# A change to a kernel

A Trainium2 kernel in raw Bass. Each change is traced through the code before it is run; then its result is given, and at the end why.

## The inputs

From the reference program:

~~~python
D_MODEL = 1024
BATCH = 1
SEQ = 256
DEPTH = 2
GRID_W = 64
CTX_LEN = 256
N_DIFF_HEADS = 6
DIFF_HEAD_DIM = 64
DIFF_V_DIM = 2 * DIFF_HEAD_DIM
N_FOURIER_GROUPS = 4
FOURIER_GROUP_DIM = 64
ATTN_QK_W = N_DIFF_HEADS * 2 * DIFF_HEAD_DIM
ATTN_V_W = N_DIFF_HEADS * DIFF_V_DIM
FOURIER_W = N_FOURIER_GROUPS * FOURIER_GROUP_DIM
EVEN_IN_W = 2 * ATTN_QK_W + ATTN_V_W + FOURIER_W
EVEN_MIX_W = ATTN_V_W + FOURIER_W
CONV_K = 3
N_EXPERTS = 16
EC_CAPACITY_FACTOR = 2
D_EXPERT = 1024
ROPE_BASE = 10000.0
Q_BLOCK = 128
EPS = 1e-6
N_EVEN = (DEPTH + 1) // 2
N_ODD = DEPTH // 2
DEPTH_2 = 1
N_MEM = 256
MIX_WIDTH = D_MODEL
M_HEADS = 4
M_WIDTH = MIX_WIDTH // 2
M_DV = M_WIDTH // M_HEADS
M_DK = M_DV // 2
CONV_K_2 = 4
CHUNK = 64
F_BIAS_LO = 3.0
F_BIAS_HI = 6.0
A_HEADS = 4
A_DV = 128
A_WIDTH = A_HEADS * A_DV
Q_LORA = 256
KV_LORA = 128
NOPE_DIM = 128
ROPE_DIM = 64
A_QK = NOPE_DIM + ROPE_DIM
ROPE_THETA = 10000.0
IN_COLS = sum(IN_SPLITS)
X_HEADS = 4
X_HD = 128
def setup_inputs(seed=0):
    out = dict(first_inputs(seed))
    for name, value in second_inputs(seed + 1).items():
        if name != "x":
            out[name + "_2"] = value
    return out
def setup_inputs(seed=0):
    import zlib
    import numpy as np
    out = dict(_drawn_inputs(seed))
    spreads = {}
    factors = {'norm_mix': 3.496,
     'norm_ffn': 4.217,
     'attn_q_norm': 8.0,
     'attn_k_norm': 8.0,
     'lam_k1': 4.058,
     'lam_q2': 4.459,
     'lam_k2': 6.682,
     'attn_subln': 5.81,
     'norm_mix_g_2': 2.934,
     'conv_b_2': 5.713,
     'b_igate_2': 197.112,
     'm_out_g_2': 29.011,
     'cq_norm_g_2': 7.738,
     'ckv_norm_g_2': 4.293,
     'qk_norm_q_2': 6.693,
     'qk_norm_k_2': 7.789,
     'a_out_g_2': 18.761,
     'norm_x_g_2': 8.0,
     'norm_mem_g_2': 8.0,
     'xq_norm_g_2': 8.0,
     'xk_norm_g_2': 8.0,
     'norm_ffn_g_2': 13.04}
    for name, (base, spread) in spreads.items():
        noise = np.random.default_rng([zlib.crc32(name.encode()), seed]).standard_normal(out[name].shape)
        drawn = base * np.exp(spread * noise) if base else spread * noise
        out[name] = __import__('jax').numpy.asarray(drawn.astype(out[name].dtype))
    for name, factor in factors.items():
        out[name] = (out[name] * factor).astype(out[name].dtype)
    return out
~~~

## The kernel

This version passes the check below. Parts that the changes do not touch are left out, as marked.

~~~python
from contextlib import ExitStack
import numpy as np
import concourse.bass as bass
from concourse import mybir
ALU = mybir.AluOpType
ACT = mybir.ActivationFunctionType
AX = mybir.AxisListType.X
F32 = mybir.dt.float32
F32R = mybir.dt.float32r
I32 = mybir.dt.int32
P = 128
D = 1024
SEQ = 256
TT = SEQ // P
KD = D // P
# ... lines 16 to 19 left out
SLOTS = 12
# ... lines 21 to 63 left out
    step = (np.arange(0, 64, 2, dtype=np.float32) / np.float32(64)).astype(np.float32)
# ... lines 65 to 82 left out
    def give(self, ins):
        self.given += 1
        ins.then_inc(self.sem, 1)
        return self.given
    def take(self, eng, n=1):
        self.taken[eng.engine] = self.taken.get(eng.engine, 0) + n
        eng.wait_ge(self.sem, self.taken[eng.engine])
# ... lines 90 to 93 left out
CONV_ORDER = [(_part, _u) for _part in ("conv_c", "conv_u", "conv_b", "out1") for _u in range(4)]
SPLIT_ORDER = (CONV_ORDER, FF_ORDER)
def weight_units(w):
# ... lines 97 to 117 left out
    first = len(units)
# ... lines 119 to 147 left out
def build(nc, w, out):
    ctx = ExitStack()
    with ctx:
        def sb(name, shape, dt=F32):
            return ctx.enter_context(nc.sbuf_tensor(name, shape, dt))
        def sem(name):
            return ctx.enter_context(nc.semaphore(name))
        with nc.sbuf_tensor("ring_split", [P, SLOTS, UNIT], F32R) as ring_split:
# ... lines 156 to 159 left out
        xn = sb("xn", [P, TT, D])
        with nc.sbuf_tensor("hT_split", [P, KD, SEQ], F32R) as hT_split:
            pass
        hT = sb("hT", [P, KD, SEQ])
# ... lines 164 to 175 left out
        with nc.sbuf_tensor("scratch_split", [P, 13824], F32R) as scratch_split:
            pass
        scratch = sb("scratch", [P, 13824])
        def carve(base, kb, *shape, parts=P):
            n = int(np.prod(shape))
            at = int(kb * 256)
            v = base[0:parts, at:at + n]
            if len(shape) == 1:
                return v
            names = "abcd"[:len(shape)]
            return v.rearrange(f"p ({' '.join(names)}) -> p {' '.join(names)}",
                               **{c: s for c, s in zip(names, shape)})
        S = scratch[:, :]
# ... lines 189 to 200 left out
        ident = tab("ident")
# ... lines 202 to 218 left out
        ctx_n = carve(S, 18, TT, D)
        ctx_raw = carve(S, 10, TT, D)
# ... lines 221 to 231 left out
        part0 = carve(S, 32, TT, D)
# ... lines 233 to 247 left out
        xT = [carve(S, 8, KD, SEQ), hT]
# ... lines 249 to 254 left out
        vm, og = carve(S, 9, TT, 4, 129), carve(S, 14, TT, 512)
        cq, ckv = carve(S, 18, TT, 256), carve(S, 20, TT, 128)
        kr = carve(S, 21, TT, 64)
        gate_cols = carve(S, 21.5, TT, 8)
        cqT, ckvT = carve(S, 22, 2, SEQ), carve(S, 24, 1, SEQ)
        qa, kv = carve(S, 25, TT, 768), carve(S, 31, TT, 1024)
        qmT, kmT = carve(S, 39, 2, SEQ), carve(S, 43, 2, SEQ)
        kaT, qaT = carve(S, 47, 4, SEQ), carve(XN, 0, 4, SEQ)
# ... lines 263 to 268 stand in the diff
        trig = tab("cos", 2, TT, 32)
        trig_t = tab("sin", 2, TT, 32)
        kxT, qx = carve(S, 32, 4, SEQ), carve(S, 36, TT, 512)
        qxT, ox, oxT = carve(S, 40, 4, SEQ), carve(S, 48, TT, 512), carve(S, 44, 4, SEQ)
        SR = scratch_split[:, :]
        h_hi, h_lo = carve(SR, 8, KD, SEQ), carve(SR, 16, KD, SEQ)
        h1_hi, h1_lo = carve(SR, 34, KD, SEQ), carve(SR, 42, KD, SEQ)
        zg_hi, zg_lo = carve(SR, 0, KD, SEQ), carve(SR, 8, KD, SEQ)
        hid = carve(S, 0, 2, 2, SEQ)
        hid_hi, hid_lo = carve(SR, 24, 2, 2, SEQ), carve(SR, 28, 2, 2, SEQ)
        banks = [ctx.enter_context(nc.psum_tensor(f"bank{b}", [P, 512], F32)) for b in range(8)]
# ... lines 280 to 282 left out
        full = [sem(f"full{b}") for b in range(8)]
        free = [sem(f"free{b}") for b in range(8)]
        loads = {n: sem(f"load_{n}") for n in ("table", "ident", "x", "ctx", "rows", "cond", "ada", "ada0.1", "ada0.2", "trig", "late", "ada1.0", "ada1.1", "ada1.2", "small", "mem", "qk_maps")}
# ... lines 286 to 288 left out
        def sig(name):
            if name not in signals:
                signals[name] = Signal(sem(name))
            return signals[name]
        place, turns, nxt, ada_open = {}, [0] * 8, [0], [True]
        def tile(pe, name, bank=None):
            if bank is None:
                if nxt[0] % 8 == 7 and ada_open[0]:
                    nxt[0] += 1
                bank = nxt[0] % 8
                nxt[0] += 1
            if turns[bank]:
                pe.wait_ge(free[bank], turns[bank])
            turns[bank] += 1
            assert name not in place, name
            place[name] = (bank, turns[bank])
            return banks[bank]
        def done(name, ins):
            ins.then_inc(full[place[name][0]], 1)
        def product(eng, name):
            b, n = place[name]
            eng.wait_ge(full[b], n)
            return banks[b]
        def copied(eng, name):
            b, n = place[name]
            eng.wait_ge(free[b], n)
        def empty(eng, name, ins):
            b, n = place[name]
            ins.then_inc(free[b], 1)
            eng.wait_ge(free[b], n)
        units = weight_units(w)
        seat, n_unit = {}, 0
# ... lines 321 to 350 left out
        w_parts = [[[ring_split[:, (base[1 + p] + at + i) % SLOTS, :] for i in (a, a + 1)] for a in (0, 2)]
                   for p, at in enumerate((TAIL, 0))]
        unit_parts_read = ({}, {})
        in0_hi = [ring_split[:, TAIL + i, :].rearrange("p (k n) -> p k n", k=KD) for i in range(2)]
        x_hi, c_hi = (ring_split[:, TAIL + i, :].rearrange("p (k s) -> p k s", k=KD) for i in (2, 3))
        x_lo, c_lo = hT_split[:, :, :], carve(scratch_split[:, :], 44, KD, SEQ)
        in0_read = {}
        def in0_lo(u):
            return ring_split[:, seating(seat[("in0", u)])[0], :].rearrange("p (k n) -> p k n", k=KD)
        release = {}
        def expert_unit(l, e, s):
# ... lines 362 to 364 left out
            q, filled = seats[seat[f"moe{l}"] + i][:2]
            return ring[:, q, :], landed[q], e * 16 + 16 * (filled - (1 if i >= TAIL and not isinstance(e, int) else 0))
        def slot(pe, key, *shape):
            q, filled, _ = seating(seat[key])
# ... lines 369 to 372 left out
        def unit_done(key, ins):
            reads[0] += 1
            ins.then_inc(unit_read, 1)
            release[seat[key]] = (unit_read, reads[0])
        def unit_done_with(key, name):
            b, n = place[name]
            release[seat[key]] = (full[b], n)
# ... lines 380 to 388 left out
        def pair_cols(k):
            return slice(256 * (k // 2) + k % 2, 256 * (k // 2) + 256, 2)
        def pe_turn_rows(pe, name, src, n=KD, paired=False):
            for b in range(n // 2):
                T = tile(pe, f"{name}.{b}")
                for i in range(4):
                    k, t = 2 * b + i // 2, i % 2
                    cols = pair_cols(k) if paired else slice(k * P, (k + 1) * P)
                    mm = nc.tensor.transpose(T[:, i * P:(i + 1) * P], src[:, t, cols], ident)
                done(f"{name}.{b}", mm)
        def pe_turn_part(pe, name, u):
            T = tile(pe, f"{name}.{u}")
            for i in range(4):
                k = 2 * u + i // 2
                mm = nc.tensor.transpose(T[:, i * P:(i + 1) * P], x[:, i % 2, k * P:(k + 1) * P], ident)
            done(f"{name}.{u}", mm)
        def pe_natural(pe, key, name, lhs, kk, width, last=True, ks=None, need=None, bank=None):
            ks = ks or range(kk)
            W = slot(pe, key, kk, width)
            T = tile(pe, name, bank=bank)
            for t in range(TT):
                for k in ks:
                    if need and t == 0 and k % 2 == 0:
                        copied(pe, f"{need}.{(k - ks[0]) // 2}")
                    mm = nc.tensor.matmul(T[:, t * 256:t * 256 + width], lhs[:, k, t * P:(t + 1) * P],
                                          W[:, k, :], start=(k == ks[0]), stop=(k == ks[-1]))
# ... lines 415 to 422 stand in the diff
                        sig(parts).take(pe)
                    for i, (ht, wt) in enumerate(((h[0], hi), (h[0], lo), (h[1], hi))):
                        mm = nc.tensor.matmul(T[:, t * 256:t * 256 + 256], ht[:, k, t * P:(t + 1) * P],
                                              wt[:, k, :], start=(k + i == 0), stop=(k == KD - 1 and i == 2))
            done(name, mm)
            in0_read[u] = (full[place[name][0]], place[name][1])
            release[seat[("in0", u)]] = in0_read[u]
# ... lines 430 to 440 left out
        def pe_ada(pe, l, ch, u):
            name = f"ada{l}.{ch // 2}"
            if ch % 2 == 0 and u == 0:
                tile(pe, name, bank=7)
            T, c0 = banks[7], (ch % 2) * 256
            W = slot(pe, (f"ada{l}.{ch}", u), 2, D)
# ... lines 447 to 456 left out
        def pe_ada_cols(pe, l, n):
# ... lines 458 to 460 left out
            for i in range(4):
                ch, b = 3 * n + i // 2, i % 2
                cols = slice(b, 256, 2) if n == 1 else slice(b * P, (b + 1) * P)
                mm = nc.tensor.transpose(T[:, i * P:(i + 1) * P], ada_rows[l][ch // 2][:, ch % 2, cols], ident)
            done(f"adaT{l}.{n}", mm)
        def pe_gate(pe, l, ch, at=(None, None)):
            for n in range(2):
                T = tile(pe, f"gate{l}.{ch}.{n}", bank=at[n])
                for j in range(2):
                    mm = nc.tensor.matmul(T[:, j * 256:j * 256 + 256], pick_ada[:, 2 * n + j, :],
                                          ada_rows[l][ch // 2][:, ch % 2, :], start=True, stop=True)
                done(f"gate{l}.{ch}.{n}", mm)
        def pe_attend(pe, name, n_it, keys, score, value, lag=1):
# ... lines 474 to 477 left out
            def turn(i):
# ... lines 479 to 481 left out
                for b in range(keys(i)):
                    mm = nc.tensor.transpose(T[:, b * P:(b + 1) * P], e[:, b * P:(b + 1) * P], ident)
# ... lines 484 to 494 left out
                if 1 <= i <= n_it:
                    turn(i - 1)
                if i >= 2:
                    weigh(i - 2)
        dc = TABLE["dft_cos"][0] / 256.0
        att_sc, att_e, att_eT = carve(TB, dc, 2, SEQ), carve(TB, dc + 2, 2, SEQ), carve(S, 52, 2, SEQ)
        def pe_split_unit(pe, p, n):
# ... lines 502 to 514 stand in the diff
            done(name, mm)
            b, c = place[name]
            unit_parts_read[p][n] = (full[b], c)
        def pe_natural_split(pe, p, n, name, h, bank=None):
            hi, lo = pe_split_unit(pe, p, n)
            T = tile(pe, name, bank=bank)
            for t in range(TT):
                for k in range(KD):
                    if n == CONV_ORDER.index(("out1", 0)) and t == 0 and k % 2 == 0:
                        sig("zg_split").take(pe)
                    for i, (ht, wt) in enumerate(((h[0], hi), (h[0], lo), (h[1], hi))):
                        mm = nc.tensor.matmul(T[:, t * 256:t * 256 + 256], ht[:, k, t * P:(t + 1) * P],
                                              wt[:, k, :], start=(k + i == 0), stop=(k == KD - 1 and i == 2))
            done(name, mm)
            b, c = place[name]
            unit_parts_read[p][n] = (full[b], c)
# ... lines 531 to 537 left out
        def pe_router_turn(pe, l, u):
            sig("x_ready").take(pe)
            T = tile(pe, f"xT{l}.{u}", bank=4 + u % 2)
            for i in range(4):
                mm = nc.tensor.transpose(T[:, i * P:(i + 1) * P], x[:, i % 2, pair_cols(2 * u + i // 2)], ident)
            done(f"xT{l}.{u}", mm)
        def pe_router_logits(pe, l, u):
            if u == 0:
                tile(pe, f"lgp{l}", bank=0)
                sig("router_scaled").take(pe)
            copied(pe, f"xT{l}.{u}")
            for k in (2 * u, 2 * u + 1):
                j = k % 4
                mm = nc.tensor.matmul(banks[0][32 * j:32 * j + 32, 0:SEQ], router[:, l, k, :], xT[l][:, k, :],
# ... lines 552 to 554 left out
        def pe_moe(pe, l):
            copied(pe, f"lgp{l}")
            T = tile(pe, f"lgn{l}", bank=1)
# ... lines 558 to 562 left out
            T = tile(pe, f"affT{l}", bank=0)
            for t in range(TT):
                mm = nc.tensor.transpose(T[0:16, t * P:(t + 1) * P], aff[:, t, :], ident)
# ... lines 566 to 579 left out
            for b in range(4):
                if turns[b]:
                    pe.wait_ge(free[b], turns[b])
# ... lines 583 to 585 left out
            def expert(e):
# ... lines 587 to 621 left out
                for j in range(4):
                    W, there_sem, count = expert_unit(l, e, 8 + j)
                    pe.wait_ge(there_sem, count)
                    for b in range(2):
                        for g in range(4):
                            mm = nc.tensor.matmul(
                                Y[32 * g:32 * g + 32, 0:256], actT[:, b, 32 * j:32 * j + 32],
                                W[:, b * D + g * 256:b * D + (g + 1) * 256],
# ... lines 630 to 633 left out
                for t in range(TT):
                    for g in range(4):
                        mm = nc.tensor.matmul(banks[4 + g][:, t * 256:(t + 1) * 256],
                                              comb[32 * g:32 * g + 32, t * P:(t + 1) * P],
                                              y_s[32 * g:32 * g + 32, :], start=False, stop=False,
                                              skip_group_check=True)
# ... lines 640 to 645 left out
        def pe_turn_rows_after(pe, name, src=None, paired=False):
            sig("xn_ready").take(pe)
            sig("xn2_ready").take(pe)
            pe_turn_rows(pe, name, xn if src is None else src, paired=paired)
# ... lines 650 to 655 left out
        def _(pe):
            pe.wait_ge(loads["ident"], 16)
            pe.wait_ge(loads["cond"], 32)
            T = tile(pe, "cond")
            done("cond", nc.tensor.transpose(T[:, 0:16], cond_rows[:, :], ident[0:16, 0:16]))
            copied(pe, "cond")
            for ch in (0, 1):
                for u in range(4):
                    pe_ada(pe, 0, ch, u)
                if ch == 0:
                    pe_turn_rows_after(pe, "nx")
            pe.wait_ge(loads["rows"], 16 * (len(ROWS) + 1))
            T = tile(pe, "vec")
            nc.tensor.transpose(T[:, 0:NROWS], vec_rows[0:NROWS, :], ident[0:NROWS, 0:NROWS])
            for a in range(2):
                mm = nc.tensor.transpose(T[:, P + 8 * a:P + 8 * a + 8], ffn_rows[:, a::2], ident[0:8, 0:8])
            done("vec", mm)
            pe_ada_cols(pe, 0, 0)
# ... lines 674 to 681 stand in the diff
                    if u < 8:
                        pe_ada(pe, 0, 2 + i // 4, i % 4)
                    else:
                        pe_ada(pe, 1, 0, i - 16)
                if u in (7, 8):
                    sig("rope_ready").take(pe, 4 if u == 7 else 2)
                for i in {7: (2, 3), 8: (4, 5, 0, 1)}.get(u, ()):
                    src = q0[:, i, :] if i < 2 else k0[:, i - 2, :]
                    for g in range(2):
                        T = tile(pe, f"qkT{i}.{g}")
                        for h in range(3):
                            mm = nc.tensor.transpose(T[:, h * P:(h + 1) * P],
                                                     src[:, (3 * g + h) * P:(3 * g + h + 1) * P], ident)
# ... lines 695 to 725 left out
            def turn0(i):
                sig("diff_ready").take(pe)
                T = tile(pe, f"aT{i}")
                for b in range(4):
                    mm = nc.tensor.transpose(T[:, b * P:(b + 1) * P], probs0[:, i % 2, 0, b * P:(b + 1) * P], ident)
# ... lines 731 to 741 left out
            for i in range(2 * HD + 2):
# ... lines 743 to 746 left out
                elif i == 5:
                    pe_ada_cols(pe, 0, 1)
                    pe_gate(pe, 0, 2)
# ... lines 750 to 763 left out
            for u in range(4):
                pe_natural(pe, ("out0", u), f"out0f.{u}", hT, KD, 256, last=False, ks=range(HD, KD))
# ... lines 766 to 768 left out
            for u in range(4):
                pe_natural(pe, ("out0", u), f"out0.{u}", hT, KD, 256, ks=range(HD), need="o0T" if u == 0 else None,
                           bank=2 + u % 2)
                if u >= 1:
                    pe_router_turn(pe, 0, u - 1)
                if u >= 2:
                    pe_router_logits(pe, 0, u - 2)
            for u in range(4):
                pe_ada(pe, 1, 5, u)
            ada_open[0] = False
            pe_router_logits(pe, 0, 2)
# ... lines 780 to 790 stand in the diff
                else:
                    pe_natural_split(pe, 0, n, f"out1.{u}", (zg_hi, zg_lo), bank=2 + u % 2)
                    if u >= 1:
                        pe_router_turn(pe, 1, u - 1)
                    if u >= 2:
                        pe_router_logits(pe, 1, u - 2)
            pe_router_logits(pe, 1, 2)
# ... lines 798 to 803 left out
            pe_turned(pe, ("in2", 0), "in2.0", hT, KD, need="n2")
            sig("r2_ready").take(pe)
            T = tile(pe, "rbc")
            for t in range(TT):
                mm = nc.tensor.matmul(T[:, t * P:(t + 1) * P], rs2[:, t:t + 1].to_broadcast([P, P]), ident,
                                      start=True, stop=True)
            done("rbc", mm)
            pe_turned(pe, ("in2", 1), "in2.1", hT, KD)
            pe_turn_rows_after(pe, "nm", mem_n)
            for u in range(2, 8):
                pe_natural(pe, ("in2", u), f"in2.{u}", hT, KD, 256 if u < 7 else 200)
            sig("gate_cols").take(pe)
            T = tile(pe, "in2.8")
            for g in range(2):
                for t in range(TT):
                    mm = nc.tensor.transpose(T[0:4, g * SEQ + t * P:g * SEQ + (t + 1) * P],
                                             gate_cols[:, t, 4 * g:4 * g + 4], ident)
# ... lines 821 to 826 left out
            for i, r in enumerate((3, 1)):
                for t in range(TT):
                    mm = nc.tensor.transpose(T[:, 8 * i + 4 * t:8 * i + 4 * t + 4],
                                             g_rows[:, r, t * P:(t + 1) * P], ident[0:4, 0:4])
# ... lines 831 to 879 left out
            for j in range(2):
                pair = [tile(pe, f"ms{2 * j + b}") for b in range(2)]
# ... lines 882 to 971 left out
            for n, (name, u) in enumerate(FF_ORDER):
                if name == "ff1":
                    pe_turned_split(pe, 1, n, f"ff1.{u}", (h_hi, h_lo), bank=u % 4)
                else:
                    sig("w_split").take(pe)
                    release[seat[(name, u)]] = (sig("w_split").sem, sig("w_split").taken[pe.engine])
                    hi, lo = (z[n % 2].rearrange("p (a n) -> p a n", a=2) for z in w_parts[1])
# ... lines 979 to 992 left out
        ss = stat(12)
# ... lines 994 to 997 left out
        first = stat(4)
        pieces = stat(8).rearrange("p (t n) -> p t n", t=2)
# ... lines 1000 to 1008 left out
        ATT = {"b": (lambda i: i % 2 + 1, oa), "c": (lambda i: 2, ox)}
# ... lines 1010 to 1012 left out
        def modulation(l, sub):
            c = (2 * l, 1, 2 * l)[sub]
            return lambda k: (gain[:, l, sub, k:k + 1], ada_col[:, c, 2 * (sub // 2), k:k + 1])
# ... lines 1016 to 1018 left out
        def _(v):
            V = nc.vector
            def step(ins):
                v_step.give(ins)
                v.wait_ge(v_step.sem, v_step.given)
            def give(name, ins):
                sig(name).give(ins)
                v.wait_ge(sig(name).sem, sig(name).given)
            def bc(ap, shape):
                return ap.to_broadcast(shape)
            def rms(stats, parts, last=None):
                for a, n, width in parts:
                    ins = V.tensor_scalar(stats[:, a:a + n], stats[:, a:a + n], 1.0 / width, EPS, ALU.mult, ALU.add)
                    if (a, n, width) != parts[-1]:
                        step(ins)
                give("mean_ready", ins)
                sig("root_ready").take(v)
                tot = sum(n for _, n, _ in parts)
                ins = V.reciprocal(stats[:, 0:tot], stats[:, 0:tot])
                if last is None:
                    step(ins)
                else:
                    give(last, ins)
            def norm_rows(src, dst, stats=ss, parts=None):
                sig("squares_ready").take(v)
                if parts:
                    step(V.tensor_reduce(stats[:, 0:2], pieces[:, :, 0:parts], AX, ALU.add))
                rms(stats, [(0, 2, D)], "scale_ready")
                give("xn_ready", V.tensor_scalar(dst[:, 0, :], src[:, 0, :], stats[:, 0:1], None, ALU.mult))
            def turned(name, dst, mod, tiles, k0=0):
                for b in tiles:
                    T = product(v, f"{name}.{b}")
                    for i in range(2):
                        k = k0 + 2 * b + i
                        g, s = mod(k)
                        ins = V.tensor_scalar(dst[:, k, :], T[:, i * SEQ:(i + 1) * SEQ], g, s, ALU.mult,
                                              *(() if s is None else (ALU.add,)))
                    empty(v, f"{name}.{b}", ins)
# ... lines 1057 to 1085 left out
            def ada_cols(l, n):
# ... lines 1087 to 1092 left out
                for c, sub in (((0, 0), (1, 1)) if n == 0 and l == 0 else ((0, 2 * n),)):
                    out_, scale = gain[:, l, sub, :], ada_col[:, 2 * l + c, 2 * n + 1, :]
                    own = vcol("norm_mix", 8 * l, 8)
                    if n == 1:
                        out_, scale = (z.rearrange("p (u a) -> p a u", a=2) for z in (out_, scale))
# ... lines 1098 to 1142 left out
            def moe(l):
# ... lines 1144 to 1175 left out
                def take(e, n):
                    rank = bc(tab("rank").unsqueeze(1), [P, n, CAP])
                    for t in range(TT):
                        ins = V.tensor_tensor(take_p[:, t, e:e + n, :],
                                              bc(order_n[:, t, e:e + n].unsqueeze(2), [P, n, CAP]), rank, ALU.is_equal)
                        if t == 0:
                            step(ins)
                    return ins
# ... lines 1184 to 1187 left out
                def expert(e):
                    first = isinstance(e, int) and l == 0
# ... lines 1190 to 1219 left out
                    V.tensor_copy(comb, banks[1][:, 256:512]).then_inc(comb_ready, 1)
# ... lines 1221 to 1224 left out
                    V.tensor_tensor(act_s, banks[0][:, 256:512], silu_s, ALU.mult).then_inc(act_ready, 1)
                    v.wait_ge(MOE_READ, e * 12 + (12 * e0 + 12))
                    V.tensor_tensor(y_s, banks[3][:, 0:256], gate[:, 0:256], ALU.mult).then_inc(y_ready, 1)
# ... lines 1228 to 1230 left out
                for b in range(4):
# ... lines 1232 to 1234 left out
                    ins.then_inc(free[place[f"moe_acc{l}.{b}"][0]], 1)
                for b in range(4):
                    copied(v, f"moe_acc{l}.{b}")
            def split_rows(name, h, hi, lo):
                for i in range(2):
                    half = slice(4 * i, 4 * i + 4)
# ... lines 1241 to 1250 left out
                give("in0_split", V.tensor_tensor(in0_lo(u), W, in0_hi[u % 2], ALU.subtract))
            def rest_of_weights(p, n):
                q, filled, _ = seating(seat[SPLIT_ORDER[p][n]])
                hi, lo = w_parts[p]
# ... lines 1255 to 1271 left out
            for u in range(9):
# ... lines 1273 to 1279 left out
                dst = (q0, k0, v0)[u // 3]
# ... lines 1281 to 1310 left out
            def diff_max(i):
                for m in range(2):
                    T = product(v, f"a{i}.{m}")
                    step(V.tensor_reduce(nm[:, i % 2, m:m + 1], T[:, :], AX, ALU.max))
                give("diff_max", V.tensor_scalar(nm[:, i % 2, :], nm[:, i % 2, :], -0.125, None, ALU.mult))
            def diff_weights(i):
# ... lines 1317 to 1319 left out
                step(V.reciprocal(first[:, i % 4:i % 4 + 1], s_[:, 0:1]))
# ... lines 1321 to 1325 left out
            def diff_out(i):
                h, t = i // 2, i % 2
                T = product(v, f"ao{i}")
                empty(v, f"ao{i}", V.tensor_scalar(o0[:, t, h * P:(h + 1) * P], T[:, 0:P],
                                                   first[:, i % 4:i % 4 + 1], None, ALU.mult))
# ... lines 1331 to 1346 left out
            for t in range(TT):
                o3 = o0[:, t, :].rearrange("p (h d) -> p h d", d=P)
                group_norm(o3, HD, P, tmp_a.rearrange("p (h d) -> p h d", d=P), ss, 0)
                rms(ss, [(0, HD, P)])
                ins = V.tensor_tensor(o3, o3, bc(ss[:, 0:HD].unsqueeze(2), [P, HD, P]), ALU.mult)
                if t == 0:
                    step(ins)
            give("o0_ready", ins)
            turned("o0T", hT, lambda k: (subln, None), (0, 2))
# ... lines 1356 to 1369 stand in the diff
            scaled_router(1)
            V.memset(cu[:, :, 0:1], 0.0)
            step(V.memset(cu[:, :, SEQ + 1:SEQ + 2], 0.0))
            def taps(u):
                sig("first_tap").take(v)
                for k in (2 * u, 2 * u + 1):
                    for i in (1, 2):
# ... lines 1377 to 1379 left out
            for u in range(4):
# ... lines 1381 to 1384 left out
                sig("cu_ready").give(V.tensor_copy(st[:, 254:255], ident[:, 0:1]))
# ... lines 1386 to 1389 left out
            for u in range(4):
# ... lines 1391 to 1393 left out
                give("zg_split", V.tensor_tensor(zg_lo[:, 2 * u:2 * u + 2, :], zg[:, 2 * u:2 * u + 2, :],
                                                 zg_hi[:, 2 * u:2 * u + 2, :], ALU.subtract))
# ... lines 1396 to 1399 left out
            turned("n2", hT, plain("norm_mix_g_2"), (2, 3))
            sig("squares_ready").take(v)
            step(V.tensor_reduce(rs2, pieces[:, :, 0:2], AX, ALU.add))
            rms(rs2, [(0, 2, D)], "r2_ready")
# ... lines 1404 to 1566 left out
            def attend(name):
                keys, dst = ATT[name]
# ... lines 1569 to 1635 left out
                    give("h4_split", V.tensor_copy(st[:, 249:250], ident[:, 0:1]))
# ... lines 1637 to 1644 left out
            for n, (name, u) in enumerate(FF_ORDER):
# ... lines 1646 to 1652 left out
                if name == "ff1":
                    sig("hid_hi").take(v)
                    give("hid_split", V.tensor_tensor(hid_lo[:, u % 2, :, :], hid[:, u % 2, :, :],
                                                      hid_hi[:, u % 2, :, :], ALU.subtract))
# ... lines 1657 to 1663 left out
        def _(s):
            A = nc.scalar
            def step(ins):
                s_step.give(ins)
                s.wait_ge(s_step.sem, s_step.given)
            def squares(src, junk, stats=ss):
                for t in range(TT):
                    ins = A.activation(junk[:, t, :], src[:, t, :], ACT.Square, accum_out=stats[:, t:t + 1])
                sig("squares_ready").give(ins)
                scaled(src, junk, stats)
            def scaled(src, dst, stats):
                roots(stats, 2)
                sig("scale_ready").take(s)
                sig("xn2_ready").give(A.activation(dst[:, 1, :], src[:, 1, :], ACT.Copy, scale=stats[:, 1:2]))
            def load_table(func):
                A.activation(st[:, 250:251], ident[:, 0:1], func)
            def squares_of_x(parts, updated=None, turns=None):
                load_table(ACT.Sqrt)
                for i in range(4):
                    if turns is not None and i >= 2:
                        T = product(s, f"xT{turns}.{i - 2}")
                        empty(s, f"xT{turns}.{i - 2}", A.copy(
                            xT[turns][:, 2 * i - 4:2 * i - 2, :].rearrange("p k s -> p (k s)"), T[:, :]))
# ... lines 1687 to 1689 left out
                        copied(s, f"{updated}.{i}")
                        copied(s, f"{updated}.{i + 1}")
                    n = D // parts
                    for t, c in ([(0, i), (1, i)] if parts == 4 else [(i % 2, i // 2)]):
                        ins = A.activation(xn[:, t, c * n:(c + 1) * n], x[:, t, c * n:(c + 1) * n], ACT.Square,
                                           accum_out=pieces[:, t, c:c + 1])
                sig("squares_ready").give(ins)
# ... lines 1697 to 1703 stand in the diff
            def turned(name, dst, mod, tiles, k0=0):
                for b in tiles:
                    T = product(s, f"{name}.{b}")
                    for i in range(2):
                        k = k0 + 2 * b + i
                        g, sh = mod(k)
                        src = T[:, i * SEQ:(i + 1) * SEQ]
                        if sh is None:
                            ins = A.activation(dst[:, k, :], src, ACT.Copy, scale=g)
                        else:
                            ins = A.activation(dst[:, k, :], src, ACT.Identity, bias=sh, scale=g)
                    empty(s, f"{name}.{b}", ins)
            def gate_out(l, ch):
                for n in range(2):
                    T = product(s, f"gate{l}.{ch}.{n}")
                    empty(s, f"gate{l}.{ch}.{n}", A.copy(gate[:, n * 512:(n + 1) * 512], T[:, :]))
            def moe(l):
                squares_of_x(4, turns=l)
# ... lines 1722 to 1724 left out
                for b in range(4):
                    bank, n = place[f"moe_acc{l}.{b}"]
                    s.wait_ge(free[bank], n - 1)
                    A.activation(banks[bank][:, :], table[:, 0:512], ACT.Copy, scale=0.0).then_inc(full[bank], 1)
                T = product(s, f"gate{l}.5")
                empty(s, f"gate{l}.5", A.copy(gate[:, 0:256], T[:, 0:256]))
                load_table(ACT.Silu)
                e0 = NEXP * l
                def expert(e):
                    first = isinstance(e, int) and l == 0
                    s.wait_ge(gathered, e + (e0 + 1))
                    A.copy(xg_s, banks[2][:, 0:256]).then_inc(rows_copied, 1)
                    s.wait_ge(MOE_READ, e * 12 + (12 * e0 + 8))
                    if not first:
                        s.wait_ge(act_ready, e + e0)
                    A.activation(silu_s, banks[0][:, 0:256], ACT.Silu).then_inc(silu_ready, 1)
                    s.wait_ge(act_turned, e + (e0 + 1))
                    A.copy(actT.rearrange("p b c -> p (b c)"), banks[1][:, 0:256]).then_inc(actT_ready, 1)
# ... lines 1743 to 1745 left out
            def round_weights(p, n):
                if n >= 2:
                    s.wait_ge(*unit_parts_read[p][n - 2])
                q, filled, _ = seating(seat[SPLIT_ORDER[p][n]])
                s.wait_ge(landed[q], 16 * filled)
                sig("w_hi").give(A.copy(w_parts[p][0][n % 2], ring[:, q, :]))
            s.dma_start(cond_rows[0:8, :], w["c"].rearrange("a (k p) -> (a k) p", p=P)).then_inc(loads["cond"], 16)
            s.dma_start(cond_rows[8:16, :], w["c_ctx"].rearrange("(k p) -> k p", p=P)).then_inc(loads["cond"], 16)
            s.dma_start(ident, w["constants"][:, 0:P]).then_inc(loads["ident"], 16)
# ... lines 1755 to 1763 left out
            def rounded_rows(name, h, hi):
                for i in range(2):
                    half = slice(4 * i, 4 * i + 4)
# ... lines 1767 to 1769 left out
            def round_in0(u):
                if u >= 2:
                    s.wait_ge(*in0_read[u - 2])
# ... lines 1773 to 1806 left out
            def heads_turned(rows):
                for i in rows:
                    for g in range(2):
                        T = product(s, f"qkT{i}.{g}")[:, 0:384].rearrange("p (h s) -> p h s", h=3)
                        dst, t = (q0T, i) if i < 2 else (k0T, i - 2)
                        empty(s, f"qkT{i}.{g}", A.copy(dst[:, 3 * g:3 * g + 3, t * P:(t + 1) * P], T))
            for u in range(6, 9):
                T = product(s, f"in0c.{u}")[:, :].rearrange("p (t n) -> p t n", t=2)
                c = (u % 3) * 256
                if u == 8:
                    roots(ss, 12)
                empty(s, f"in0c.{u}", A.copy(v0[:, 2:4, c:c + 256], T))
                if u < 8:
                    round_in0(u + 2)
                    roots(ss, 12)
# ... lines 1822 to 1824 left out
            empty(s, "in0.9", A.copy(f0, T))
            nm, es = (z.rearrange("p (b m) -> p b m", b=2) for z in (nmax, esum))
            for i in range(2 * HD + 1):
                if i < 2 * HD:
# ... lines 1829 to 1831 left out
                    for m in range(2):
                        T = product(s, f"a{i}.{m}")
                        empty(s, f"a{i}.{m}", A.activation(probs0[:, i % 2, m, :], T[:, :], ACT.Exp,
                                                           bias=nm[:, i % 2, m:m + 1], scale=0.125,
                                                           accum_out=es[:, i % 2, m:m + 1]))
                if i >= 1:
# ... lines 1838 to 1841 left out
                    empty(s, f"aT{n}", A.copy(w0T[:, n % 2, :, :].rearrange("p b c -> p (b c)"), T[:, :]))
                if i == 2:
                    T = product(s, "dft1")
                    empty(s, "dft1", A.copy(spec[:, 1, :, :].rearrange("p b s -> p (b s)"), T[:, :]))
                if i == 4:
                    T = product(s, "fourier")
                    empty(s, "fourier", A.copy(hT[:, 6:8, :].rearrange("p k s -> p (k s)"), T[:, :]))
                if i == 6:
                    gate_out(0, 2)
            sig("gain_ready").take(s, 2)
            def part_out(name, u, dst):
                T = product(s, f"{name}.{u}")[:, :].rearrange("p (t n) -> p t n", t=2)
                empty(s, f"{name}.{u}", A.copy(dst[:, :, u * 256:(u + 1) * 256], T))
            roots(ss, HD)
            part_out("out0f", 0, part0)
            part_out("out0f", 1, part0)
            roots(ss, HD)
            part_out("out0f", 2, part0)
            part_out("out0f", 3, part0)
            turned("o0T", hT, lambda k: (subln, None), (1,))
            moe(0)
# ... lines 1863 to 1879 stand in the diff
                round_weights(0, n + 2)
                if part == "conv_u":
                    sig("cu_ready").take(s)
                    for k in (2 * u, 2 * u + 1):
                        ins = A.activation(zc[:, k, :], cu[:, k, 0:SEQ], ACT.Copy, scale=vcol("conv_w", k))
                    sig("first_tap").give(ins)
            moe(1)
            def piece_squares(quarters, n):
                for i in quarters:
                    for t in range(TT):
                        ins = A.activation(xn[:, t, i * n:(i + 1) * n], x[:, t, i * n:(i + 1) * n], ACT.Square,
                                           accum_out=pieces[:, t, i:i + 1])
                return ins
            load_table(ACT.Sqrt)
            turned("n2", hT, plain("norm_mix_g_2"), (0, 1))
            for b in range(4):
                copied(s, f"moe_acc1.{b}")
            sig("squares_ready").give(piece_squares(range(2), 512))
            roots(rs2, 2)
# ... lines 1899 to 1903 left out
            turned("nm", memT, plain("norm_mem_g_2"), (1, 3))
            sig("r2_ready").take(s)
            for u in (4, 5):
                T = product(s, f"in2.{u}")[:, :].rearrange("p (t n) -> p t n", t=2)
                for t in range(TT):
                    ins = A.activation(og[:, t, (u - 4) * 256:(u - 3) * 256], T[:, t, :], ACT.Sigmoid, scale=rs2[:, t:t + 1])
                empty(s, f"in2.{u}", ins)
            sig("absf_ready").take(s)
            step(A.activation(g_rows2[:, 1, :], g_rows2[:, 0, :], ACT.Exp, scale=-1.0))
            sig("softplus_ready").give(A.activation(g_rows2[:, 2, :], g_rows2[:, 1, :], ACT.Ln, bias=1.0))
            def keys_values(u):
                T = product(s, f"kvx.{u}")[:, :].rearrange("p (t n) -> p t n", t=2)
                dst, c = (kx, vx)[u // 2], (u % 2) * 256
                empty(s, f"kvx.{u}", A.copy(dst[:, :, c:c + 256], T))
            keys_values(0)
            copied(s, "gcol")
            step(A.activation(emj, acol[:, 8:16], ACT.Exp, scale=-1.0))
            sig("decay_in").take(s)
            roots(ss, 6)
            for h in range(4):
                for t in range(TT):
                    ins = A.activation(decay[:, h, t, :], decay[:, h, t, :], ACT.Exp,
                                       bias=acol[:, 4 * t + h:4 * t + h + 1])
# ... lines 1927 to 1929 left out
            empty(s, "ckvT", A.activation(ckvT[:, 0, :], T[:, 0:SEQ], ACT.Copy, scale=vcol("ckv_norm_g_2")))
# ... lines 1931 to 1956 left out
            def attend(name):
                keys, _ = ATT[name]
                for i in range(9):
                    if i < 8:
# ... lines 1961 to 1965 left out
                        ins = A.activation(att_e[:, i % 2, 0:n], src, ACT.Exp, bias=amax[:, i % 2:i % 2 + 1],
                                           scale=SC2["b"] if name == "b" else score_scale(i),
# ... lines 1968 to 2002 left out
            for b in range(4):
                T = product(s, f"n4.{b}")
                for i in range(2):
                    k = 2 * b + i
                    ins = A.activation(h_hi[:, k, :], T[:, i * SEQ:(i + 1) * SEQ], ACT.Copy,
                                       scale=vcol("norm_ffn_g_2", k))
# ... lines 2009 to 2011 left out
            for n, (name, u) in enumerate(FF_ORDER):
# ... lines 2013 to 2020 left out
                if name == "ff1":
                    copied(s, f"ff1.{u}")
                    if u >= 2:
                        s.wait_ge(*unit_parts_read[1][FF_ORDER.index(("ff2", u - 2))])
                    sig("hid_hi").give(A.copy(hid_hi[:, u % 2, :, :], hid[:, u % 2, :, :]))
        @block.gpsimd
        def _(g):
# ... lines 2028 to 2049 left out
            for dst, src in small:
                g.dma_start(dst, src, allow_slow_non_contiguous=True).then_inc(loads["small"], 16)
            product(g, "in0c.4")
            for dst, src in late:
                g.dma_start(dst, src, allow_slow_non_contiguous=True).then_inc(loads["late"], 16)
# ... lines 2055 to 2065 left out
        def _(sp):
            def room(g):
# ... lines 2068 to 2070 left out
                if before is not None:
                    sp.wait_ge(*release[before])
            for item in units:
                if item in ("moe0", "moe1"):
# ... lines 2075 to 2077 left out
                    def load_expert(e, s):
                        rows = mats[s // 4][e, (s % 4) * 256:(s % 4 + 1) * 256, :] if isinstance(e, int) else \
                            mats[s // 4][e][(s % 4) * 256:(s % 4 + 1) * 256, :]
                        dst, there_sem, _ = expert_unit(l, e, s)
                        sp.dma_start(dst, rows.rearrange("(p a) n -> p (a n)", a=2)).then_inc(there_sem, 16)
                    left = (("ao11", "o0T.2", "out0.3", "lgp0"), ("conv_b.3", "out1.3", "out1.3", "lgp1"))[l]
                    turn_of = ({4: (0, 1), 8: (2,), SLOTS: (3,)}, {TAIL: (0,), SLOTS: (1, 2, 3)})[l]
                    for s in range(SLOTS + 1):
# ... lines 2086 to 2091 left out
                        if l == 0 and s < SLOTS - TAIL:
                            sp.wait_ge(*in0_read[9 if s < 3 else 8])
                        if l == 1 and s >= TAIL:
                            sp.wait_ge(*unit_parts_read[0][len(CONV_ORDER) - 1])
# ... lines 2096 to 2108 left out
                    if l == 1:
                        sp.wait_ge(*release[g0 + SLOTS * (NEXP - 1)])
# ... lines 2111 to 2135 left out
TAIL = 8
# ... lines 2137 to 2165 left out
~~~

## The check

Each version is built for the chip and then run in the instruction-level simulator with its race detector on. The run must end, and the outputs must be finite and agree with the reference within bounds. A version can fail by a data race, a semaphore race, a deadlock, NaN or inf, wrong values, a read of memory that it has not written, or a refusal by the build. The simulator fills memory that was never written with NaN and refuses most reads of bytes that still belong to an earlier tile.

## Change 1, to the kernel above

~~~diff
--- before.py
+++ after.py
@@ -263,6 +263,7 @@
         qrT, krT = carve(GT, 0, 4, SEQ, parts=64), carve(S, 51, SEQ, parts=64)
         hm, oa = carve(S, 0, TT, 512), carve(S, 4, TT, 512)
         rbc = carve(S, 41, SEQ)
+        diag = carve(S, 33, TT, P)
         g_rows = carve(TB, TABLE["dft_cos"][0] / 256.0, 4, SEQ, parts=4)
         g_rows2 = carve(S, 24, 4, SEQ, parts=4)
         sq_t = carve(S, 20, 2, 512)
@@ -415,8 +416,31 @@
             done(name, mm)
             if last:
                 unit_done_with(key, name)
+        def pe_in0_first(pe, T, h, hi, lo):
+            def run(ht, wt, ks, first=False, last=False):
+                for t in range(TT):
+                    for k in ks:
+                        mm = nc.tensor.matmul(T[:, t * 256:t * 256 + 256], ht[:, k, t * P:(t + 1) * P], wt[:, k, :],
+                                              start=(first and k == 0), stop=(last and k == KD - 1), skip_group_check=True)
+                return mm
+            sig("in0_hi").take(pe)
+            for half in range(2):
+                sig("in0_rows_hi").take(pe)
+                run(h[0], hi, range(4 * half, 4 * half + 4), first=True)
+            sig("in0_split").take(pe)
+            run(h[0], lo, range(KD))
+            for half in range(2):
+                sig("x_split").take(pe)
+                mm = run(h[1], hi, range(4 * half, 4 * half + 4), last=True)
+            done("in0.0", mm)
+            in0_read[0] = (full[place["in0.0"][0]], place["in0.0"][1])
+            release[seat[("in0", 0)]] = in0_read[0]
         def pe_in0(pe, u, name, h, parts=None):
             T, hi, lo = tile(pe, name), in0_hi[u % 2], in0_lo(u)
+            if name == "in0.0":
+                pe_in0_first(pe, T, h, hi, lo)
+                return
+            sig("in0_split").take(pe) if name == f"in0.{u}" else None
             for t in range(TT):
                 for k in range(KD):
                     if parts and t == 0 and k % 4 == 0:
@@ -502,13 +526,35 @@
             sig("w_split").take(pe)
             release[seat[SPLIT_ORDER[p][n]]] = (sig("w_split").sem, sig("w_split").taken[pe.engine])
             return [z[n % 2].rearrange("p (k n) -> p k n", k=KD) for z in w_parts[p]]
+        def pe_split_first(pe, p, name, h, bank):
+            T = tile(pe, name, bank=bank)
+            hi, lo = (z[0].rearrange("p (k n) -> p k n", k=KD) for z in w_parts[p])
+            def run(wt, ht, ks, first=False, last=False):
+                for m in range(2):
+                    for k in ks:
+                        mm = nc.tensor.matmul(T[:, m * SEQ:(m + 1) * SEQ], wt[:, k, m * P:(m + 1) * P], ht[:, k, :],
+                                              start=(first and k == 0), stop=(last and k == KD - 1), skip_group_check=True)
+                return mm
+            sig("w_hi").take(pe, (1, len(CONV_ORDER))[p])
+            for b in range(4):
+                sig(("h1_hi", "h4_hi")[p]).take(pe)
+                run(hi, h[0], (2 * b, 2 * b + 1), first=True)
+            pe_split_unit(pe, p, 0)
+            run(lo, h[0], range(KD))
+            for b in range(4):
+                sig(("h_split", "h4_split")[p]).take(pe)
+                mm = run(hi, h[1], (2 * b, 2 * b + 1), last=True)
+            done(name, mm)
+            b, c = place[name]
+            unit_parts_read[p][0] = (full[b], c)
         def pe_turned_split(pe, p, n, name, h, bank=None):
+            if n == 0:
+                pe_split_first(pe, p, name, h, bank)
+                return
             hi, lo = pe_split_unit(pe, p, n)
             T = tile(pe, name, bank=bank)
             for m in range(2):
                 for k in range(KD):
-                    if n == 0 and m == 0 and k % (4, 2)[p] == 0:
-                        sig(("h_split", "h4_split")[p]).take(pe)
                     for i, (wt, ht) in enumerate(((hi, h[0]), (hi, h[1]), (lo, h[0]))):
                         mm = nc.tensor.matmul(T[:, m * SEQ:(m + 1) * SEQ], wt[:, k, m * P:(m + 1) * P],
                                               ht[:, k, :], start=(k + i == 0), stop=(k == KD - 1 and i == 2))
@@ -674,8 +720,7 @@
             for u in range(10):
                 if u == 2:
                     pe_turn_rows_after(pe, "nc", ctx_n)
-                sig("in0_split").take(pe)
-                pe_in0(pe, u, f"in0.{u}", (x_hi, x_lo), "x_split" if u == 0 else None)
+                pe_in0(pe, u, f"in0.{u}", (x_hi, x_lo))
                 if 3 <= u < 9:
                     pe_in0(pe, u, f"in0c.{u}", (c_hi, c_lo), "c_split" if u == 3 else None)
                 for i in (2 * u, 2 * u + 1):
@@ -780,11 +825,18 @@
             pe_router_turn(pe, 0, 3)
             pe_router_logits(pe, 0, 3)
             pe_moe(pe, 0)
-            pe_gate(pe, 1, 2)
             pe_ada_cols(pe, 1, 1)
-            pe_turn_rows_after(pe, "n1")
+            sig("diag_ready").take(pe)
+            for b in range(4):
+                T = tile(pe, f"n1.{b}")
+                for i in range(4):
+                    k = 2 * b + i // 2
+                    mm = nc.tensor.matmul(T[:, i * P:(i + 1) * P], x[:, i % 2, k * P:(k + 1) * P], diag[:, i % 2, :],
+                                          start=True, stop=True)
+                done(f"n1.{b}", mm)
             for n, (part, u) in enumerate(CONV_ORDER):
                 if n == 4:
+                    pe_gate(pe, 1, 2)
                     pe_router_bias(pe, 1)
                 if part != "out1":
                     pe_turned_split(pe, 0, n, f"{part}.{u}", (h1_hi, h1_lo))
@@ -1356,14 +1408,27 @@
             scaled_router(0)
             residual("out0", 4, ["gate0.2.0", "gate0.2.1"], "x_ready", (part0, "out0f"))
             moe(0)
-            norm_rows(x, xn, ss, 2)
+            sig("squares_ready").take(v)
+            step(V.tensor_reduce(ss[:, 0:2], pieces[:, :, 0:2], AX, ALU.add))
+            rms(ss, [(0, 2, D)])
+            for t in range(TT):
+                ins = V.tensor_scalar(diag[:, t, :], ident, ss[:, t:t + 1], None, ALU.mult)
+            give("diag_ready", ins)
             ada_cols(1, 1)
+            for b in range(2):
+                T = product(v, f"n1.{b}")
+                for i in range(2):
+                    k = 2 * b + i
+                    g, sh = modulation(1, 0)(k)
+                    ins = V.tensor_scalar(hT[:, k, :], T[:, i * SEQ:(i + 1) * SEQ], g, sh, ALU.mult, ALU.add)
+                sig("h1_hi").take(v)
+                empty(v, f"n1.{b}", ins)
             rest_of_weights(0, 0)
-            turned("n1", hT, modulation(1, 0), (0, 2))
-            for half in (slice(0, 4), slice(4, 8)):
-                copied(v, f"n1.{half.start // 2 + 1}")
-                sig("h_hi").take(v)
-                give("h_split", V.tensor_tensor(h1_lo[:, half, :], hT[:, half, :], h1_hi[:, half, :], ALU.subtract))
+            sig("h1_hi").take(v, 2)
+            for b in range(4):
+                pair = slice(2 * b, 2 * b + 2)
+                copied(v, f"n1.{b}")
+                give("h_split", V.tensor_tensor(h1_lo[:, pair, :], hT[:, pair, :], h1_hi[:, pair, :], ALU.subtract))
             rest_of_weights(0, 1)
             for n in range(4):
                 rest_of_weights(0, n + 2)
@@ -1697,7 +1762,10 @@
                 if turns is not None:
                     T = product(s, f"xT{turns}.2")
                     empty(s, f"xT{turns}.2", A.copy(xT[turns][:, 4:6, :].rearrange("p k s -> p (k s)"), T[:, :]))
-                scaled(x, xn, ss)
+                roots(ss, 2)
+                if turns is not None:
+                    sig("scale_ready").take(s)
+                    sig("xn2_ready").give(A.activation(xn[:, 1, :], x[:, 1, :], ACT.Copy, scale=ss[:, 1:2]))
             def roots(stats, n):
                 sig("mean_ready").take(s)
                 sig("root_ready").give(A.activation(stats[:, 0:n], stats[:, 0:n], ACT.Sqrt))
@@ -1863,17 +1931,25 @@
             squares_of_x(2, "moe_acc0")
             s.wait_ge(MOE_READ, 12 * NEXP)
             round_weights(0, 0)
-            gate_out(1, 2)
             sig("gain_ready").take(s)
-            for half in (slice(0, 4), slice(4, 8)):
-                turned("n1", hT, modulation(1, 0), (half.start // 2 + 1,))
-                copied(s, f"n1.{half.start // 2}")
-                sig("h_hi").give(A.copy(h1_hi[:, half, :], hT[:, half, :]))
+            def chunk(dst, b, i):
+                g, sh = modulation(1, 0)(2 * b + i)
+                T = banks[place[f"n1.{b}"][0]]
+                return A.activation(dst[:, 2 * b + i, :], T[:, i * SEQ:(i + 1) * SEQ], ACT.Identity, bias=sh, scale=g)
+            for b in range(4):
+                product(s, f"n1.{b}")
+                chunk(h1_hi, b, 0)
+                sig("h1_hi").give(chunk(h1_hi, b, 1))
+            for b in (2, 3):
+                chunk(hT, b, 0)
+                empty(s, f"n1.{b}", chunk(hT, b, 1))
             round_weights(0, 1)
             for n, (part, u) in enumerate(CONV_ORDER[:14]):
                 if part == "conv_c":
                     T = product(s, f"conv_c.{u}")
                     empty(s, f"conv_c.{u}", A.copy(cgT[:, 2 * u:2 * u + 2, :].rearrange("p k s -> p (k s)"), T[:, :]))
+                    if u == 3:
+                        gate_out(1, 2)
                 if part == "conv_b":
                     copied(s, f"conv_b.{u}")
                     sig("zg_hi").give(A.copy(zg_hi[:, 2 * u:2 * u + 2, :], zg[:, 2 * u:2 * u + 2, :]))
~~~

### Trace

1. The hunks in order:
   - `diag = carve(S, 33, TT, P)`: a new view of 256 floats, scratch KB 33 to 34.
   - `pe_in0_first`: in0.0 becomes three passes (hi·hi, hi·lo, lo·hi) in one bank, taking `in0_hi`, `in0_rows_hi`, `in0_split` and `x_split`.
   - `pe_split_first`: the same form for unit 0 of both split orders, taking `w_hi`, `h1_hi`/`h4_hi`, `w_split` and `h_split`/`h4_split`.
   - PE loop: the `in0_split` take moves into `pe_in0`.
   - PE after moe 0: `pe_gate(pe, 1, 2)` moves after conv_c; n1 is now a matmul of x by `diag`.
   - Vector: builds `diag`, writes hT 0..3 from n1.0 and n1.1, and splits in four pairs.
   - Scalar `squares_of_x`: the xn scaling happens only when `turns` is set.
   - Scalar conv part: writes `h1_hi` straight from PSUM, hT 4..7, and gate_out(1, 2) after conv_c.3.

2. `diag`: does it overlap live data? part0 is KB 32 to 40, read by `residual("out0", ...)` before `moe(0)`. h1_hi starts at KB 34, just past `diag`. The moe scratch views are left out. Vector writes `diag` before the `give("diag_ready", ins)` that PE takes, so the bytes are written before the read. On the printed lines there is no overlap.

3. n1 as a matmul: lhsT is x[:, t, 128 columns] and rhs is diag[:, t, :], both fp32 in SBUF. The product is x.T·diag(s), which is x transposed with token t scaled. Each of the four blocks is one matmul with start and stop, so nothing accumulates and clearing the bank's bits costs nothing. The scale comes from `rms(ss, [(0, 2, D)])`, whose reciprocal ends in `step`, before `V.tensor_scalar(diag[:, t, :], ident, ss[:, t:t + 1], ...)`. The values are right.

4. Removed waits: n1 no longer takes `xn_ready` and `xn2_ready`. Their givers go as well: `norm_rows` on Vector, and the `xn2_ready` give when `turns` is None. `scale_ready` loses one give and one take. `mean_ready`/`root_ready` remain one each. The counts stay paired, and `squares_of_x(4, turns=l)` keeps its take and give.

5. Cycle around n1? PE does adaT1.1, then takes `diag_ready`. Vector gives `diag_ready`, then runs `ada_cols(1, 1)`. Scalar waits `gain_ready`, then gives `h1_hi` four times without needing Vector in between. Vector takes 1, 1 and then 2 of `h1_hi`, four in all; PE takes four. No cycle appears.

6. Moved gate: if adaT1.1 gets bank s, n1 gets s+1..s+4, conv_c gets s+5, s+6, s+7 and s, and the gates get s+1 and s+2. Those two were freed by `empty(v, f"n1.{b}", ins)` for b = 0, 1, after Scalar's reads through `sig("h1_hi").take(v)`. gate_out follows conv_c.3 on Scalar, matching PE's order. This order holds.

7. `w_hi` counts: Scalar gives units 0 and 1, then n+2 for n = 0..13, so 16 for p = 0. PE takes 1, then 16 more, reaching 17, the first unit of p = 1. That is exact. The givers of `in0_rows_hi` and `h4_hi` are in lines left out, so no verdict rests on them.

8. `in0_split`: `pe_in0_first` takes it once for u = 0, and `if name == f"in0.{u}"` once for each of u = 1..9, so ten as before. in0c names do not match the test. Balanced.

9. Shared reads of n1.0: Scalar's `chunk(h1_hi, b, 0)` and Vector's `V.tensor_scalar(hT[:, k, :], T[:, ...])` both start after the same full count. Vector's `sig("h1_hi").take(v)` comes after its reads are issued. Does anything order the two readers? For b = 0, nothing does. The Trainium skill's page "PSUM — Partial Sum Buffer" counts a ScalarE read against a VectorE read of one bank and quadrant as a collision. The bytes themselves are only read, so whether the detector reports this is less certain. It stays a possible fault.

10. Accumulation in `pe_in0_first`: `run(h[0], hi, range(4 * half, 4 * half + 4), first=True)` loops t outside k, with `start=(first and k == 0)`. By hand, in one bank of 512 floats:
    - half 0, t = 0: k = 0 starts columns 0..255; k = 1, 2, 3 add.
    - half 0, t = 1: k = 0 starts columns 256..511; k = 1, 2, 3 add.
    - half 1, t = 0: k = 4 has start False on columns 0..255.
    
    What are the bits of columns 0..255 at that third line?

11. The same page states that a first matmul with the start flag clears the written bits over the whole 2 KiB bank in the quadrants it writes, not only over its own columns. Both t blocks write all 128 partitions of the same bank. So the start at t = 1, k = 0 clears the bits of columns 0..255 while that sum is still open. At half 1, t = 0, k = 4 finds clear bits and overwrites. The hi·hi terms of k = 0..3 for tokens 0..127 are lost. Later passes set no start and add normally, so nothing restores them. Columns 256..511 keep their sum.

12. Did the old loop have this? It ran all k and all three products for t = 0 before t = 1 started, so the first group was finished and clearing its bits did no harm. `skip_group_check=True` in the new code turns off the group check that could have objected.

13. `pe_split_first` repeats it: `run(hi, h[0], (2 * b, 2 * b + 1), first=True)`. At b = 0, m = 0 does k = 0, 1, then m = 1 starts with k = 0 and clears the bank. At b = 1, m = 0, k = 2 overwrites. conv_c.0 and the first ff1 unit lose k = 0, 1 in half their columns.

14. Effect: in0.0 is 256 columns of q, half of whose contraction is missing for tokens 0..127. Roughly half the sum is gone, far beyond rounding, and it stays finite. conv_c.0 and ff1.0 lose a quarter of theirs.

15. Weighing: the lost partial sums of in0.0 are certain on every schedule, since PE issues in program order and the clearing start always falls between the halves. The unordered Scalar and Vector reads of the n1 banks come second, as a possible bank conflict. Counts and orders elsewhere closed. The forecast is a run that ends with finite but wrong outputs.

Verdict before the run: it gives wrong values (chance of passing: 14 in 100).

### Result

The version failed with a data race.

~~~text
PsumBankConflict: PSUM bank conflict (core 0): Activation READ(bank5) and the earlier DVE READ(bank5) both use PSUM bank 5, partitions 0-31, and nothing orders them: the earlier instruction is DVE instruction #493 and engine Activation is only synchronized with DVE instructions through #491.
Prior Instruction I-6507 : DVE TensorScalarPtr out=[dt.float32@hT_set+256:[[2048, 128], [1, 256]]] in=[dt.float32@bank5_set+256:[[512, 128], [1, 256]], dt.float32@gain_set+25:[[48, 128], [1, 1]], dt.float32@ada_col_set+65:[[96, 128], [1, 1]]] op0=AluOpType.mult reverse0=False op1=AluOpType.add reverse1=False apply_transpose=False is_tensor_scalar_addr=False is_scalar_tensor_tensor=False is_tensor_tensor_scan=False negate_second_output=False  update:S[free5]++1
Current Instruction I-8254 : ACT Activation wait:S[full5]>=18 out=[dt.float32r@scratch_split_set+8704:[[13824, 128], [1, 256]]] in=[dt.float32@bank5_set:[[512, 128], [1, 256]], dt.float32@ada_col_set+64:[[96, 128], [1, 1]], dt.float32@gain_set+24:[[48, 128], [1, 1]], 0] func=ActivationFunctionType.Identity 
~~~

## Trying a fix

Step 9 found the reported fault. DVE #493, prior, reads `bank5` at 256 for `hT` k = 1 in n1.0; Activation reads `bank5` at 0 for `h1_hi` k = 0 (8704 = 34 * 256). Vector must take `h1_hi` before reading; its `free5` then also covers Scalar. Steps 10 to 13 require one clearing start per bank.

~~~diff
--- before.py
+++ after.py
@@ -422,5 +422,5 @@
                     for k in ks:
                         mm = nc.tensor.matmul(T[:, t * 256:t * 256 + 256], ht[:, k, t * P:(t + 1) * P], wt[:, k, :],
-                                              start=(first and k == 0), stop=(last and k == KD - 1), skip_group_check=True)
+                                              start=(first and k == 0 and t == 0), stop=(last and k == KD - 1), skip_group_check=True)
                 return mm
             sig("in0_hi").take(pe)
@@ -534,5 +534,5 @@
                     for k in ks:
                         mm = nc.tensor.matmul(T[:, m * SEQ:(m + 1) * SEQ], wt[:, k, m * P:(m + 1) * P], ht[:, k, :],
-                                              start=(first and k == 0), stop=(last and k == KD - 1), skip_group_check=True)
+                                              start=(first and k == 0 and m == 0), stop=(last and k == KD - 1), skip_group_check=True)
                 return mm
             sig("w_hi").take(pe, (1, len(CONV_ORDER))[p])
@@ -1418,9 +1418,9 @@
             for b in range(2):
                 T = product(v, f"n1.{b}")
+                sig("h1_hi").take(v)
                 for i in range(2):
                     k = 2 * b + i
                     g, sh = modulation(1, 0)(k)
                     ins = V.tensor_scalar(hT[:, k, :], T[:, i * SEQ:(i + 1) * SEQ], g, sh, ALU.mult, ALU.add)
-                sig("h1_hi").take(v)
                 empty(v, f"n1.{b}", ins)
             rest_of_weights(0, 0)
~~~

Scalar gives `h1_hi` after both its reads of each n1 bank, and Vector now reads behind that give; its takes still total four. Scalar needs only `gain_ready`, given earlier, so no cycle arises. The single start clears the bank's bits, so the second half's first product overwrites and later ones add. The risks are the left-out `h4_hi` and `in0_rows_hi` lines, or a race hidden behind the first message. These leave a pass likely but not sure. Chance of passing: 76 in 100.

The patched version passed the check.

The run confirms that the patched version passes the check; it was not run on a chip. The patch cures the fault: the two engines' reads within n1.0's bank, and within n1.1's, no longer overlap. No run tested the two start hunks alone. "both its reads of each n1 bank" fails for n1.2 and n1.3, which Scalar reads again for hT. "needs only `gain_ready`" omits `product(s, f"n1.{b}")`; "given earlier" guesses at left-out lines of `ada_cols`.

## Why change 1 failed

The deciding rule is in the message and in the Trainium skill's PSUM page: two engines on one bank and quadrant must be ordered, reads against reads included. In the passing kernel Vector turned tiles 0 and 2 and Scalar tiles 1 and 3, so each n1 bank had one reader. That page measured colliding reads returning wrong data on trn2, so on a chip wrong data is to be expected where the two overlap; this kernel was not run there.

The trace in hindsight. Step 9 found the exact pair and wrote "For b = 0, nothing does", then left it at "It stays a possible fault". It doubted that reads alone would be reported, although the page it cited counts reads against reads and the check lists a race detector. The order of `product`, the reads and `sig("h1_hi").take(v)` shows that no wait stands between them. Step 9 also stopped at b = 0, although n1.1 has the same gap: the one count of `h1_hi` that Vector has taken by then covers only Scalar's reads of n1.0.

Step 6 gave a false reason. `empty` puts its increment on `ins`, which was issued before `sig("h1_hi").take(v)`, so the free count did not follow Scalar's reads. The moved gates still come after those reads, because PE itself takes `h1_hi` four times in `pe_split_first`.

Step 15 then ranked the faults wrongly. Wrong values are compared only after the run ends, while an unordered pair stops it earlier, even though in0.0 executes first.

The second fault, in steps 10 to 13, follows from the PSUM page's bank-wide clear of the written bits, but the failing version stopped before its values were compared. The patched version does not have it: `t == 0` and `m == 0` limit the start, so the second half finds clear bits and overwrites once.

To carry over. When a change brings a second engine to a PSUM bank and quadrant, check that something orders the two engines' accesses, reads against reads included. A full count that two readers share orders each only against the matmul. Rank an unordered pair ahead of wrong values, which are compared only at the end.
